# A change to a kernel

A Trainium2 kernel in raw Bass. Each change is traced through the code before it is run; then its result is given, and at the end why.

## The inputs

From the reference program:

~~~python
D_MODEL = 1024
BATCH = 1
SEQ = 256
DEPTH = 2
N_MIXERS = 2
CONV_WIDTH = 3
ATTN_GROUPS = ((128, 1), (512, 4), (2048, 16))
N_GROUPS = len(ATTN_GROUPS)
HEADS_PER_GROUP = 5
HEAD_DIM = 64
ATTN_WIDTH = N_GROUPS * HEADS_PER_GROUP * HEAD_DIM
ROPE_THETA = 10000.0
D_FF = 2816
N_EXPERTS = 8
TOP_K = 2
D_FF_EXPERT = 2816
RMS_EPS = 1e-6
N_EVEN = (DEPTH + 1) // 2
N_ODD = DEPTH // 2
CTX_LEN = 256
GRID_W = 64
N_EVEN_2 = (DEPTH + 1) // 2
N_ODD_2 = DEPTH // 2
EPS = 1e-6
ML_HEADS = 4
ML_DQK = 128
ML_DV = 128
ML_CHUNK = 64
ML_QK_W = ML_HEADS * ML_DQK
ML_W = ML_HEADS * ML_DV
ML_GATES = 4 * ML_HEADS
GLA_HEADS = 4
GLA_DK = 64
GLA_DV = 128
GLA_LR = 16
GLA_TAU = 16.0
GLA_CHUNK = 32
GLA_QK_W = GLA_HEADS * GLA_DK
GLA_W = GLA_HEADS * GLA_DV
MIX_W = ML_W + GLA_W
IN_SIZES = (ML_QK_W, ML_QK_W, ML_W, ML_W, ML_GATES, GLA_QK_W, GLA_QK_W, GLA_W, GLA_W, 2 * GLA_LR)
IN_WIDTH = sum(IN_SIZES)
RW_HEAD = 64
RW_HEADS = D_MODEL // RW_HEAD
RW_DECAY_LR = 64
RW_A_LR = 64
def setup_inputs(seed=0):
    out = dict(first_inputs(seed))
    for name, value in second_inputs(seed + 1).items():
        if name != "x":
            out[name + "_2"] = value
    return out
def setup_inputs(seed=0):
    import zlib
    import numpy as np
    out = dict(_drawn_inputs(seed))
    spreads = {}
    factors = {'ffn_conv_b_2': 6.811,
     'ev_conv_b_2': 33.261,
     'ev_gla_b_2': 4.989,
     'ev_head_g_2': 64.0,
     'rw_w1_2': 8.0,
     'rw_w2_2': 8.0,
     'rw_a0_2': 4.938,
     'rw_a1_2': 5.036,
     'rw_a2_2': 4.935}
    for name, (base, spread) in spreads.items():
        noise = np.random.default_rng([zlib.crc32(name.encode()), seed]).standard_normal(out[name].shape)
        drawn = base * np.exp(spread * noise) if base else spread * noise
        out[name] = jnp.asarray(drawn.astype(out[name].dtype))
    for name, factor in factors.items():
        out[name] = (out[name] * factor).astype(out[name].dtype)
    return out
~~~

## The kernel

This version passes the check below. Parts that the changes do not touch are left out, as marked.

~~~python
import numpy as np
import concourse.bass as bass
from concourse import mybir
F32 = mybir.dt.float32
I32 = mybir.dt.int32
U32 = mybir.dt.uint32
ALU = mybir.AluOpType
ACT = mybir.ActivationFunctionType
AX = mybir.AxisListType
P = 128
D = 1024
KD = D // P
S = 256
T = 2 * S
F = 2816
KF = F // P
# ... lines 17 to 23 left out
LAT = slice(S, T)
CTX = slice(0, S)
GRID_W = 64
CH = 64
# ... lines 28 to 34 left out
    at, out = 0, {}
# ... lines 36 to 42 left out
U_UP, U_DOWN = 22, 11
# ... lines 44 to 46 left out
WIDE = 512
class Signal:
    def __init__(self, nc, name):
        self.sem = nc.alloc_semaphore(name)
        self.base = 0
    def at(self, n):
        return self.base + n
class Share:
    def __init__(self, sem, base):
        self.sem, self.base = sem, base
    def at(self, n):
        return self.base + n
class Link:
    def __init__(self, signal, eng):
        self.s, self.eng, self.n, self.turn, self.per = signal, eng, 0, None, 0
# ... lines 62 to 81 left out
class Kernel:
    def __init__(self, nc, aps):
# ... lines 84 to 86 left out
        self.X = sb("X", [P, KD, T])
        self.H = sb("H", [P, KD, T])
        self.W = sb("W", [P, 16384])
# ... lines 90 to 95 left out
        self.ps = nc.alloc_psum_tensor("ps", [P, 8, 512], F32)
# ... lines 97 to 102 left out
        self.hat = sb("hat", [P, 4, P])
# ... lines 104 to 128 left out
    def shared(self, name, n):
        if name not in self.by_name:
            self.by_name[name] = Signal(self.nc, name)
        s = self.by_name[name]
        s.base += n
        return Share(s.sem, s.base - n)
# ... lines 135 to 149 left out
def parts_of_pairs(unit):
    q, end = 4 * unit, 4 * unit + 4
    while q < end:
        pair, at = divmod(q, KF // 2)
        n = min(end - q, KF // 2 - at)
        yield pair, at, n, q % 4, at + n == KF // 2
        q += n
class Plan:
    def __init__(self, owner, more=0, seven=0, early=0, first=1, paired=None):
        self.product, self.paired = {}, paired
# ... lines 160 to 188 left out
        self.total = n
    def at(self, u):
        return self.place[0, u]
    def beside(self, u):
        i, last = self.place[0, u] + 1, len(self.order)
        while i < last and self.order[i][0] == 1:
            yield i, self.order[i][1]
            i += 1
# ... lines 197 to 199 left out
def refill(k, sp, unit_done, n_units, turn=None, per=0, total_units=None, ahead=None, first=0):
# ... lines 201 to 210 left out
def gemm(k, pe, n_out, kt, rhs, out, before, signals, first=0, turn=None, rounds=0, plan=None, ada=None, ready=None,
         abreast=1, shared_bank=False, more=None):
# ... lines 213 to 216 left out
        at = u if plan is None else plan.at(u)
# ... lines 218 to 233 left out
class Modulation:
    def __init__(self, k, groups, c, width, bank, done=None):
        self.k, self.groups, self.c, self.width, self.bank = k, groups, c, width, bank
        self.done = done or k.mm
        self.units = groups * KD // 4
        self.at = 7 if width == 1 else 22
        part = self.at + 32
        first = 0 if width == 1 else 312
        self.spread = k.spread[:, first:first + KD * part].rearrange("p (k n) -> p k n", k=KD)
# ... lines 243 to 256 left out
class Several:
    def __init__(self, *each):
        self.each = each
        self.units = sum(m.units for m in each)
        self.done = each[0].done if each else None
# ... lines 262 to 266 left out
class Filling:
    def __init__(self, k, ada, place):
        self.k, self.ada, self.place, self.given = k, ada, place, 0
        self.done, self.base = ada.done, ada.done.base
        self.done.base += ada.units
# ... lines 272 to 281 left out
    def wait(self, eng, n=None):
        eng.wait_ge(self.done.sem, self.base + (self.ada.units if n is None else n))
def stage_start(k, ada, rms):
# ... lines 285 to 287 left out
    with nc.Block() as block:
        @block.sync
        def _(sp):
# ... lines 291 to 294 left out
            sp.dma_start(k.X[:, :, LAT], k.a["tokens"][:, :, LAT]).then_inc(k.dma.sem, 16)
# ... lines 296 to 304 left out
        def _(pe):
# ... lines 306 to 311 stand in the diff
            act.activation(k.cs[:, :], k.vec[:, VEC["c"].start:VEC["c2"].stop], ACT.Silu).then_inc(k.act.sem, 1)
            act.wait_ge(k.dma.sem, 48)
            for o in range(KD):
                rms.square(act, o, k.X[:, o, LAT])
# ... lines 316 to 330 left out
class Finish:
    def __init__(self, k, ada, rows, tail, bank=5):
        self.k, self.ada, self.rows, self.tail, self.bank = k, ada, rows, tail, bank
        self.copied, self.turned, self.taken = (k.shared("modulation_" + n, 1) for n in ("copied", "turned", "taken"))
        self.n = ada.width * ada.groups
# ... lines 336 to 346 left out
    def vector(self, dve):
        k = self.k
        link = Link(k.dvel, dve)
        dve.wait_ge(self.turned.sem, self.turned.at(1))
        self.tail(dve, link, k.ps[:, self.bank, 0:4 * self.n].rearrange("p (s o h) -> p o s h", s=4, h=self.ada.width))
        link.close()
        dve.sem_inc(self.taken.sem, 1)
# ... lines 354 to 388 left out
def ada1(k, bank, groups=6, done=None):
    return Modulation(k, groups, 0, 1, bank, done)
def ada2(k, bank, done=None):
    return Modulation(k, 12, 8, 2, bank, done)
class Rms:
    COLUMNS, SPREAD = 4, 5
    def __init__(self, k, name, blocks, at, squares=KD):
        self.k, self.blocks = k, blocks
        self.squares = k.shared(f"{name}_squares", squares)
        self.sums, self.mean, self.root, self.inverse, self.spread = (
            k.shared(f"{name}_{n}", 1) for n in ("sums", "mean", "root", "inverse", "spread"))
        self.own = slice(min(blocks), max(blocks) + 1)
        self.r = k.sm[:, at:at + NB]
        self.first = True
    def add_up(self, pe, x, blocks):
        for n, b in enumerate(blocks):
            mm = pe.matmul(self.k.ps[:, self.COLUMNS, b:b + 1], lhsT=x[:, n * P:(n + 1) * P], rhs=self.k.ones[:, 0:1],
                           start=self.first, stop=True, skip_group_check=True)
            self.first = False
        return mm
    def invert(self, dve):
        own = self.own
        dve.wait_ge(self.sums.sem, self.sums.at(1))
# ... lines 412 to 427 left out
class ContextSums:
    def __init__(self, k):
        self.k = k
        self.tiles = [k.W[:, 12288 + S * i:12288 + S * (i + 1)] for i in range(KD)]
        self.squares, self.added = (k.shared(f"context_{n}", c) for n, c in (("squares", KD), ("added", KD - 1)))
    def scalar(self, act):
        for i in range(KD):
            act.activation(self.tiles[i], self.k.X[:, i, CTX], ACT.Square).then_inc(self.squares.sem, 1)
    def pool(self, pool):
        for i in range(1, KD):
            pool.wait_ge(self.squares.sem, self.squares.at(i + 1))
            if i > 1:
                pool.wait_ge(self.added.sem, self.added.at(i - 1))
            pool.tensor_tensor(self.tiles[0], self.tiles[0], self.tiles[i], ALU.add).then_inc(self.added.sem, 1)
    def tensor(self, pe, rms):
# ... lines 443 to 451 stand in the diff
        if o >= 2:
# ... lines 453 to 467 stand in the diff
    def __init__(self, k, sq, total):
        super().__init__(k, LAT, sq, total)
        self.own = slice(0, NB)
        self.kept = k.sm[:, 420:422]
# ... lines 472 to 477 left out
class EarlyContext:
    def __init__(self, k, scale, shift):
        self.k, self.scale, self.shift = k, scale, shift
        self.tiles = [k.const[:, 3 * P + i * S:3 * P + (i + 1) * S] for i in range(KD - 1)] + [k.reset[:, 0:S]]
        self.normed, self.copied = k.shared("context_normed", KD), k.shared("context_copied", KD)
    def spread(k):
        return k.ps[:, 3, 0:S]
    def vector(self, dve):
        k = self.k
        for i in range(KD):
            dve.tensor_tensor(self.tiles[i], k.X[:, i, CTX], EarlyContext.spread(k), ALU.mult).then_inc(self.normed.sem, 1)
# ... lines 489 to 495 left out
class Ahead(Beside):
    SUMS = 7
    def __init__(self, k, cols, sq, total, xy, yy):
        super().__init__(k, cols, sq, total)
        n = cols.stop - cols.start
        self.cols, self.n = cols, n
        self.crossed, self.cross_sums = k.shared("crossed", 4), k.shared("cross_sums", 1)
        self.xy, self.yy = [x[:, 0:n] for x in xy], [x[:, 0:n] for x in yy]
        self.first_cross = True
    def cross(self, dve, link, o, Y):
        y = Y[:, o, 0:self.n]
        at = 2 if o == 0 else o % 2
# ... lines 508 to 533 left out
    def add_totals(self, pe):
        pe.wait_ge(self.added.sem, self.added.at(KD - 2))
        self.add_up(pe, self.total, self.blocks)
        pe.wait_ge(self.crossed.sem, self.crossed.at(2))
        self.cross_up(pe, self.xy[2], 0)
        self.cross_up(pe, self.yy[2], NB)
    def add_last(self, pe):
        pe.wait_ge(self.squares.sem, self.squares.at(KD))
        self.add_up(pe, self.sq[1], self.blocks).then_inc(self.sums.sem, 1)
        pe.wait_ge(self.crossed.sem, self.crossed.at(3))
        self.cross_up(pe, self.xy[1], 0)
        pe.wait_ge(self.crossed.sem, self.crossed.at(4))
        self.cross_up(pe, self.yy[1], NB).then_inc(self.cross_sums.sem, 1)
class Weighed(Ahead):
    SQUARES = 4
    def __init__(self, k, cols, sq, xy):
        Rms.__init__(self, k, "beside", range(cols.start // P, cols.stop // P), 400)
        self.cols, self.n = cols, cols.stop - cols.start
        self.sq, self.xy = [x[:, 0:self.n] for x in sq], [x[:, 0:self.n] for x in xy]
        self.crossed, self.cross_sums = k.shared("crossed", 2), k.shared("cross_sums", 1)
        self.first_cross = True
        self.weighed, self.weights = k.shared("weighed", KD - 1), k.shared("weights_known", 1)
        self.two = k.sm[:, 424:440].rearrange("p (o n) -> p o n", n=2)
        self.first_weighed = True
# ... lines 558 to 561 left out
    def square(self, act, o, src):
        if o >= self.SQUARES:
            act.wait_ge(self.weighed.sem, self.weighed.at(o - self.SQUARES + 1))
        act.activation(self.sq[o % self.SQUARES], src, ACT.Square).then_inc(self.squares.sem, 1)
    def add_up_weighed(self, pe, o):
        if o == 0:
            pe.wait_ge(self.weights.sem, self.weights.at(1))
        pe.wait_ge(self.squares.sem, self.squares.at(o + 1))
# ... lines 570 to 573 left out
        mm.then_inc(self.weighed.sem if o < KD - 1 else self.sums.sem, 1)
# ... lines 575 to 579 left out
        at = 2 if o == 0 else o % 2
# ... lines 581 to 591 left out
    def add_totals(self, pe):
        pe.wait_ge(self.crossed.sem, self.crossed.at(1))
        self.cross_up(pe, self.xy[2], 0)
    def add_last(self, pe):
        self.add_up_weighed(pe, KD - 1)
        pe.wait_ge(self.crossed.sem, self.crossed.at(2))
        self.cross_up(pe, self.xy[1], 0).then_inc(self.cross_sums.sem, 1)
class Norm:
    def __init__(self, k, cols, scale, shift, rms):
        self.k, self.cols, self.scale, self.shift, self.rms = k, cols, scale, shift, rms
# ... lines 602 to 608 stand in the diff
        self.rms.invert(dve)
        for i in range(KD):
            dve.tensor_tensor(k.H[:, i, cols], k.X[:, i, cols], k.ps[:, Rms.SPREAD, cols], ALU.mult).then_inc(self.normed.sem, 1)
# ... lines 612 to 621 left out
class AfterY(Norm):
    PARTS, BY_POOL, OWN = (0, 1, 3, 2, 5, 4, 7, 6), (3, 5, 7), (0, 1, 2, 4, 6)
    def __init__(self, k, cols, scale, shift, before, Y):
        super().__init__(k, cols, scale, shift, Rms(k, "after", range(cols.start // P, cols.stop // P), 404, squares=0))
        self.rms.SPREAD = 7
        self.before, self.Y, self.n = before, Y, cols.stop - cols.start
        self.part, self.changed, self.odd = k.shared("part", KD), k.shared("changed", KD - 3), k.shared("odd_changed", 3)
        self.sums_of_x, self.tail = k.sm[:, 408:412], k.sm[:, 412:416]
# ... lines 630 to 633 left out
    def vector(self, dve, then=lambda i: None, later=0):
        k, cols, Y, before, rms = self.k, self.cols, self.Y, self.before, self.rms
# ... lines 636 to 638 left out
        dve.wait_ge(before.sums.sem, before.sums.at(1))
# ... lines 640 to 655 left out
        def change(i):
            dve.wait_ge(self.part.sem, self.part.at(self.PARTS.index(i) + 1))
            dve.tensor_tensor(k.X[:, i, cols], k.X[:, i, cols], Y[:, i, 0:self.n], ALU.add).then_inc(self.changed.sem, 1)
        def scaled(i):
# ... lines 660 to 663 left out
            dve.tensor_tensor(k.H[:, i, cols], k.X[:, i, cols], k.ps[:, rms.SPREAD, cols], ALU.mult).then_inc(self.normed.sem, 1)
# ... lines 665 to 681 left out
        k, cols = self.k, self.cols
# ... lines 683 to 695 left out
class AfterFirst(Norm):
    def __init__(self, k, early, scale, shift, pairs, g):
        super().__init__(k, LAT, scale, shift, Rms(k, "after", range(NB), 404, squares=2 * KD))
        self.early = early
        self.g, self.pairs = g, pairs
        self.paired, self.first_spread, self.changed = k.shared("paired", 1), k.shared("first_spread", 1), k.shared("changed", KD)
        self.before = k.sm[:, 400:404]
        self.six, self.context, self.part = k.sm[:, 402:408], k.sm[:, 420:422], k.sm[:, 416:418]
        self.sums_of_x = k.sm[:, 408:412]
    def tensor(self, pe, beside):
        k, rms = self.k, self.rms
# ... lines 707 to 712 left out
        rms.blocks = (2, 3)
# ... lines 714 to 721 left out
    def vector(self, dve):
        k, rms, part = self.k, self.rms, self.part
# ... lines 724 to 726 left out
        total = self.pairs[0]
# ... lines 728 to 754 left out
    def scalar(self, act):
        k, rms = self.k, self.rms
        for i in range(KD):
            act.activation(self.pairs[i][:, 0:S], k.X[:, i, LAT], ACT.Square).then_inc(rms.squares.sem, 1)
            act.activation(self.pairs[i][:, S:2 * S], k.X[:, i, LAT], ACT.Square, scale=self.g(i)).then_inc(rms.squares.sem, 1)
# ... lines 760 to 767 left out
def norm1(k, i, rms):
    m = k.mod1
    return Norm(k, LAT, lambda t, h: m[:, i, 8 + t:9 + t], lambda t, h: m[:, i, t:t + 1], rms)
# ... lines 771 to 773 left out
class Gate:
    def __init__(self, k, layer, which, cols):
        self.k, self.layer, self.which, self.cols = k, layer, which, cols
        self.g = k.sm[:, 0:16].rearrange("p (t h) -> p t h", h=2)
        self.known = k.shared("gate_known", 1)
        self.halves = [(h, c) for h, c in enumerate((CTX, LAT)) if c.start >= cols.start and c.stop <= cols.stop]
    def vector(self, dve):
        v = 3 * self.which + 2
        dve.tensor_tensor(self.g, self.k.mod2[:, self.layer, v * 8:v * 8 + 8, :],
                          self.k.v("norm_g2", self.layer * 32 + (2 * self.which + 1) * 8, 8).unsqueeze(2).to_broadcast([P, 8, 2]),
                          ALU.mult).then_inc(self.known.sem, 1)
# ... lines 785 to 790 left out
def stage_last(k, Y, rms):
    scaled, out_ready, stored = k.shared("part", KD), k.shared("changed", KD), k.dma
    with k.nc.Block() as block:
        @block.sync
        def _(sp):
            for i in range(KD):
                sp.wait_ge(out_ready.sem, out_ready.at(i + 1))
                sp.dma_start(k.a["out"][:, i, :], k.X[:, i, LAT]).then_inc(stored.sem, 16)
# ... lines 799 to 805 stand in the diff
            rms.take_root(act)
        @block.vector
        def _(dve):
            rms.invert(dve)
            for i in range(KD + 1):
                if i < KD:
                    dve.tensor_tensor(Y[:, i, 0:S], Y[:, i, 0:S], k.ps[:, Rms.SPREAD, LAT], ALU.mult).then_inc(scaled.sem, 1)
                if i:
                    dve.wait_ge(scaled.sem, scaled.at(i))
                    dve.tensor_tensor(k.X[:, i - 1, LAT], k.X[:, i - 1, LAT], Y[:, i - 1, 0:S], ALU.add).then_inc(out_ready.sem, 1)
CONV_ORDER = [o for i in range(8) for o in (16 + i, 8 + i)] + list(range(8))
def stage_conv_in(k, ada, pre):
# ... lines 818 to 822 left out
    unit_done, out_done, signals, total = p.unit_done, p.out_done, p.signals, p.total
# ... lines 824 to 838 left out
    with nc.Block() as block:
        @block.sync
        def _(sp):
            refill(k, sp, unit_done, 12)
            sp.dma_start(k.X[:, :, CTX], k.a["tokens"][:, :, CTX]).then_inc(k.dma.sem, 16)
# ... lines 844 to 846 left out
        def _(pe):
# ... lines 848 to 852 left out
            def sums_done(u):
                pe.wait_ge(k.dve.sem, k.dve.at(done["S4", u] if u > 1 else done["T4", 0]))
# ... lines 855 to 871 left out
        def _(dve):
# ... lines 873 to 878 left out
            def outputs(u):
                dve.wait_ge(k.act.sem, k.act.at(done["first", u]))
                dve.wait_ge(k.dve.sem, k.dve.at(done["C12", u]))
# ... lines 882 to 910 left out
def stage_out_residual(k, x, gate, rms, finishes, context=None):
    nc = k.nc
    unit_done, out_done, signals, total = plan([i // KD for i in range(8 * KD)])
    with nc.Block() as block:
# ... lines 915 to 918 left out
        def _(pe):
            def before(o):
# ... lines 921 to 923 left out
                    pe.wait_ge(k.dve.sem, k.dve.at(o - 3))
# ... lines 925 to 930 stand in the diff
                if o % 2 == 0 and o // 2 < len(finishes):
                    finishes[o // 2].vector(dve)
                dve.wait_ge(k.mm.sem, k.mm.at(out_done[o]))
                dve.scalar_tensor_tensor(k.X[:, o, LAT], k.ps[:, o % 4, 0:S], gate(o), k.X[:, o, LAT],
                                         ALU.mult, ALU.add).then_inc(k.dve.sem, 1)
        @block.scalar
        def _(act):
            if context:
                context.scalar(act)
            for finish in finishes:
                finish.scalar(act)
            for o in range(8):
                act.wait_ge(k.dve.sem, k.dve.at(o + 1))
                rms.square(act, o, k.X[:, o, LAT])
# ... lines 945 to 952 left out
class Seven:
    P1, P6, P7, P5, P2, P4, P3 = range(1, 8)
    FIRST, SEVENTH, FIFTH, SIXTH = 0, 1, 2, 3
    def __init__(self, k, plan, B, n, at, done):
# ... lines 957 to 959 left out
        free = [at]
# ... lines 961 to 963 left out
        self.T = [None] + [take(4 * h).rearrange("p (k t) -> p k t", k=4) for _ in range(4)]
        self.S = [take(4 * WIDE).rearrange("p (s n) -> p s n", s=4) for _ in range(2)]
# ... lines 966 to 969 left out
    def quarter(self, u):
        w = self.k.ring[:, self.k.slot(self.plan.at(u)), :]
        return lambda a, b: w[:, WIDE * (2 * a + b - 3):WIDE * (2 * a + b - 2)]
# ... lines 973 to 977 left out
        k, S, T, B, done = self.k, self.S[u % 2], self.T, self.B, self.done
        A = self.quarter(u)
# ... lines 980 to 985 left out
        after = lambda name, u: pe.wait_ge(k.dve.sem, k.dve.at(done[name, u]))
# ... lines 987 to 1005 left out
        k, T, B, done = self.k, self.T, self.B, self.done
# ... lines 1007 to 1012 left out
    def sums(self, dve, u):
        k, S, done = self.k, self.S[u % 2], self.done
        A = self.quarter(u)
# ... lines 1016 to 1023 left out
        dve.wait_ge(k.dve.sem, k.dve.at(done["S2", u]))
# ... lines 1025 to 1036 left out
    def late(self, dve, u):
        k, h = self.k, self.h
        self.product_done(dve, u, self.P4)
# ... lines 1040 to 1045 stand in the diff
    def __init__(self, k, plan, A, T, sums, x1, u2, u3, v, c, banks, done):
        self.k, self.plan, self.A, self.h, self.done = k, plan, A, S // 2, done
        self.T1, self.T2, self.T4 = (T[n * self.K2:(n + 1) * self.K2] for n in range(3))
        self.sums_at, self.x1, self.u2, self.u3, self.v, self.c, self.banks = sums, x1, u2, u3, v, c, banks
    def B(self, a, b):
        return lambda kk: self.A[:, (a - 1) * self.K2 + kk, (b - 1) * self.h:b * self.h]
    def quarter(self, u):
        return super().quarter(self.plan.paired + u)
# ... lines 1054 to 1061 left out
        eng.wait_ge(self.k.mm.sem, self.k.mm.at(self.plan.product["pair", pair] + n))
    def unit_over(self, eng, u):
        eng.wait_ge(self.k.mm.sem, self.k.mm.at(self.plan.unit_done[self.plan.at(self.plan.paired + u)]))
    def products(self, pe, u, bank_free, after=lambda pair, n: None):
        k, A = self.k, self.quarter(u)
        S2, S3, S4 = self.sums_at[u % 2]
        self.landed(pe, u)
        for pair, first, n, q, ends in parts_of_pairs(u):
# ... lines 1070 to 1103 left out
        k, kk, A, h = self.k, f % self.K2, self.A, self.h
# ... lines 1105 to 1113 left out
    def token_sums_order(f):
        kk = f % Paired.K2
# ... lines 1116 to 1134 stand in the diff
        dve.tensor_tensor(S4, A(1, 2), S2, ALU.subtract).then_inc(k.dve.sem, 1)
    LOWER = ("U2", "U3", "V", "C22", "C21")
# ... lines 1137 to 1157 left out
def stage_swiglu(k, i, ada, pre, rms, finish):
# ... lines 1159 to 1162 left out
    unit_done, out_done, signals, total = p.unit_done, p.out_done, p.signals, p.total
    A = k.W[:, 0:KF * S].rearrange("p (o t) -> p o t", o=KF)
    sil = k.W[:, KF * S:(KF + 2) * S].rearrange("p (o t) -> p o t", o=2)
    n_units, last = U_DOWN, KD // 2 - 1
# ... lines 1167 to 1172 left out
    for u in range(1, KF):
        for where, name, v in [(below, *x) for x in Paired.token_sums_order(u - 2)] * (u > 1) + \
                [(done, name, u) for name in ("U2", "U3", "C22")] + [(done, "A", u - 1)] * (u > 1) + \
                ([(done, s, u + 1) for s in ("S1", "S3", "S2", "S4")] if u + 1 < KF else [(below, s, 0) for s in Paired.SUMS]) + \
                [(done, "C21", u), (done, "C12", u)]:
            n += 1
            where[name, v] = n
        done["x1", u], done["half", u - 1], done["first", u] = 3 * u - 2, 3 * u - 1, 3 * u
    done["x1", 1], done["half", 0] = 2, 1
# ... lines 1182 to 1194 stand in the diff
    acts = done["half", KF - 1] = 3 * KF - 2
    below.update({("first", pair): acts + pair + 1 for pair in range(last + 1)})
    dves = n + len(by_dve)
# ... lines 1198 to 1200 left out
    paired = Paired(k, p, A, pieces, [[seven.S[b][:, m, :] for m in range(3)] for b in range(2)],
                    seven.x1[0], seven.u2[0], seven.u3[0], seven.x1[1], seven.up, (5, 4, 7, 0, 1, 3, 2), below)
    with nc.Block() as block:
# ... lines 1204 to 1207 left out
        def _(pe):
# ... lines 1209 to 1213 left out
            def sums_done(u):
                pe.wait_ge(k.dve.sem, k.dve.at(done["S4", u] if u > 1 else done["T4", 0]))
# ... lines 1216 to 1219 left out
            def bank_free(pair, n):
                if pair:
                    paired.bank_read(pe, pair - 1, n)
                elif n == paired.P5:
                    pe.wait_ge(k.act.sem, k.act.at(done["first", KF - 1]))
                elif n == paired.P4:
                    pe.wait_ge(k.dve.sem, k.dve.at(done["C21", KF - 1]))
                elif n == paired.P3:
                    pe.wait_ge(k.dve.sem, k.dve.at(done["C12", KF - 1]))
            for u in range(n_units):
                if u == n_units - 1:
                    finish.tensor(pe)
# ... lines 1232 to 1237 stand in the diff
            h = S // 2
            def second_half(u):
                act.wait_ge(k.dve.sem, k.dve.at(done["C12", u]))
# ... lines 1241 to 1249 left out
                    act.wait_ge(k.dve.sem, k.dve.at(done["A", u - 2]))
# ... lines 1251 to 1264 left out
        def _(dve):
# ... lines 1266 to 1281 left out
            for u in range(1, KF):
# ... lines 1283 to 1287 left out
                if u + 1 < KF:
                    seven.sums(dve, u + 1)
                else:
                    paired.sums(dve, 0)
# ... lines 1292 to 1295 left out
            paired.sums(dve, 1)
            def update(o, cols, src):
# ... lines 1298 to 1310 stand in the diff
                    paired.lower(dve, pair, lower)
# ... lines 1312 to 1314 left out
                    if pair < last:
                        paired.second_half(dve, pair, upper[:, h:S])
                        paired.made(dve, "C12", pair)
                        update(a, whole, upper)
                    else:
                        paired.made(dve, "C11", pair)
                        update(a, slice(0, h), upper[:, 0:h])
                        update(a, slice(h, S), paired.v)
# ... lines 1323 to 1328 stand in the diff
    k.unit += len(p.order)
def stage_attention(k, pre, ada):
    nc = k.nc
    W = k.W
    q = W[:, 0:8 * S].rearrange("p (o t) -> p o t", o=8)
    kT = W[:, 16 * S:24 * S].rearrange("p (o t) -> p o t", o=8)
    V = W[:, 24 * S:24 * S + 2 * D].rearrange("p (b d) -> p b d", b=2)
# ... lines 1336 to 1343 left out
    unit_done, out_done, signals, total = plan(owner)
# ... lines 1345 to 1435 left out
    sums = k.sm[:, 32:62]
# ... lines 1437 to 1559 left out
class Moe:
    def __init__(self, k):
        W = k.W
        self.Ht = W[:, 0:2048].rearrange("p (b d) -> p b d", b=2)
        self.A = W[:, 2048:10496].rearrange("p (f r n) -> p f r n", f=KF, r=3)
# ... lines 1565 to 1568 left out
        free = k.H[:, :, :].rearrange("p k t -> p (k t)")
# ... lines 1570 to 1708 left out
    def __init__(self, k, moe, turn, mm, act, dve, weights, landed):
        self.k, self.moe, self.turn = k, moe, turn
        self.mm, self.act, self.dve = mm, act, dve
        self.weights, self.landed = weights, landed
        W = k.W
        self.A = W[:, 2048:4864].rearrange("p (f n) -> p f n", f=KF)
        self.Hg = W[:, 4864:5888].rearrange("p (k n) -> p k n", k=KD)
        self.Y = W[:, 5888:6912]
        self.pick = W[:, 6912:7168].rearrange("p (b n) -> p b n", b=2)
        self.gated = W[:, 7168:7424].rearrange("p (b n) -> p b n", b=2)
        self.back = W[:, 7424:7680]
        self.G = W[:, 7680:8192].rearrange("p (i f) -> p i f", i=2)
# ... lines 1721 to 1727 left out
        ps = k.ps
# ... lines 1729 to 1820 left out
    ps = k.ps
# ... lines 1822 to 1824 left out
    sem = {n: k.shared("moe_" + n, 0) for n in (
        "picked", "gated", "gathered", "hg", "up", "silu", "g", "turned", "a", "backs", "back", "down",
        "y_act", "y_dve", "given", "x")}
    wait = lambda eng, name, n: eng.wait_ge(sem[name].sem, n)
# ... lines 1829 to 2021 left out
class SecondSlots:
    def __init__(self, k, moe, gate, unit0):
        self.k, self.moe, self.gate, self.unit0 = k, moe, gate, unit0
        self.uses = [len(range(s, EXPERT_UNITS, 4)) for s in range(4)]
        self.side = k.W[:, 8192:16384].rearrange("p (s n) -> p s n", s=4)
# ... lines 2027 to 2031 left out
    def turns(self, eng, body, last=lambda: None):
# ... lines 2033 to 2047 left out
        self.turns(sp, body, last=lambda: sp.sem_inc(k.turns_over, 1))
# ... lines 2049 to 2052 left out
    def vector(self, dve):
        self.turns(dve, lambda t: self.slot(t).vector(
            dve, dve.value_load(self.moe.over[0:1, bass.ds(t, 1)], min_val=0, max_val=2 * NE - 1), self.gate))
class Square:
    def __init__(self, k, cols, Y, gate, rms):
        self.k, self.cols, self.Y, self.gate, self.rms = k, cols, Y, gate, rms
        self.n = cols.stop - cols.start
        self.unit_done, self.out_done, self.signals, self.total = plan([i // KD for i in range(8 * KD)])
    def vector(self, dve):
        k = self.k
        link = Link(k.dvel, dve)
        for o in range(KD - 1):
            dve.wait_ge(k.act.sem, k.act.at(o + 1))
            self.rms.cross(dve, link, o, self.Y)
        link.close()
# ... lines 2068 to 2078 left out
def stage_last_ffn(k, Y, pre, rms):
    nc = k.nc
    layer, cols, n = 1, LAT, S
    A = k.W[:, 0:KF * n].rearrange("p (o t) -> p o t", o=KF)
# ... lines 2083 to 2085 left out
    unit_done, out_done, signals, total = p.unit_done, p.out_done, p.signals, p.total
    down0, n_units, last = 2 * KF, U_DOWN, KD // 2 - 1
    gate = Gate(k, layer, 1, cols)
    by_dve = []
    for f in range(KF + 1):
        if f < KF:
# ... lines 2092 to 2106 stand in the diff
    done = {x: m + 1 for by in (by_dve, by_act) for m, x in enumerate(by)}
    free = lambda at, m: k.W[:, 5632 + at:5632 + at + m]
    sums = [[free(1536 * b + WIDE * m, WIDE) for m in range(3)] for b in range(2)]
    pieces = [free(3584 + m * P, P) for m in range(16)] + [k.H[:, o, half * P:(half + 1) * P] for o in range(KD) for half in range(2)]
    pieces.append(k.const[:, 3 * P:4 * P])
    paired = Paired(k, p, A, pieces, sums, *(free(3072 + m * P, P) for m in range(4)), None, (4, 5, 6, 7, 0, 1, 2), done)
# ... lines 2113 to 2117 left out
    with nc.Block() as block:
# ... lines 2119 to 2122 left out
        def _(pe):
# ... lines 2124 to 2130 left out
            def bank_free(pair, name):
                if pair:
                    paired.bank_read(pe, pair - 1, name)
                elif name in (paired.P4, paired.P2, paired.P3):
                    f = KF - 1 if name == paired.P3 else KF - 2
# ... lines 2136 to 2141 stand in the diff
            gate.vector(dve)
            link = Link(k.dvel, dve)
            for f in range(KF):
# ... lines 2145 to 2156 left out
                        ins.then_inc(k.dve.sem, 1)
# ... lines 2158 to 2176 stand in the diff
                        paired.second_half(dve, pair, upper[:, n // 2:n])
        @block.gpsimd
# ... lines 2179 to 2197 left out
class Halved(Seven):
    def __init__(self, k, plan, done, T, sums, x1, u2, u3, banks, sixth):
        self.k, self.plan, self.h, self.done = k, plan, S, done
        self.T = [None, *T]
        self.S2, self.S3, self.S4 = sums
        self.x1, self.u2, self.u3 = x1, u2, u3
        self.BANKS, self.SIXTH = banks, sixth
# ... lines 2205 to 2221 left out
        k, T = self.k, self.T
        A = self.quarter(u)
# ... lines 2224 to 2242 left out
        k, T = self.k, self.T
# ... lines 2244 to 2252 left out
        k, A = self.k, self.quarter(u)
# ... lines 2254 to 2257 left out
        A = self.quarter(u)
# ... lines 2259 to 2288 left out
class Turned(Halved):
    def __init__(self, k, halved, first, products, unit, homes):
        super().__init__(k, None, halved.done, halved.T[1:], homes[0:3], *homes[3:6], halved.BANKS, halved.SIXTH)
        self.h, self.firstu, self.unit = T, first, unit
        self.product_at = lambda u: products + 7 * (u - first)
    def units(self, u):
        return [self.unit + 2 * (u - self.firstu) + n for n in range(2)]
    def quarter(self, u):
        k = self.k
        w = [k.ring[:, k.slot(n), :] for n in self.units(u)]
        return lambda a, b: w[a - 1][:, (b - 1) * 4 * S:b * 4 * S]
# ... lines 2300 to 2327 left out
def stage_both_ffn(k, Y, ada, pre, rms, finish):
    nc = k.nc
    layer, cols = 0, slice(0, T)
    A = k.W[:, 0:KF * T].rearrange("p (o t) -> p o t", o=KF)
# ... lines 2332 to 2334 left out
    unit_done, out_done, signals, total = p.unit_done, p.out_done, p.signals, p.total
# ... lines 2336 to 2339 left out
    by_dve = [("S3", 1), ("S1", 1), ("S2", 1), ("S4", 1), ("T1", 0), ("T2", 0), ("T4", 0), ("T3", 0)]
# ... lines 2341 to 2354 left out
    B = lambda a, b: k.H[:, 4 * a - 4:4 * a, S * b - S:S * b]
    token_sum = lambda at: k.W[:, at:at + 4 * S].rearrange("p (k t) -> p k t", k=4)
    levels, hat = k.const[:, 3 * P:17 * P], k.hat[:, :, :].rearrange("p a b -> p (a b)")
# ... lines 2358 to 2500 left out
        W = k.W
# ... lines 2502 to 2510 left out
        self.ends = k.sm[:, 128:134].rearrange("p (j n) -> p j n", j=2)
        self.ss, self.rstd = k.sm[:, 160:192], k.sm[:, 192:224]
        self.r = [k.sm[:, 224 + 4 * i:228 + 4 * i] for i in range(2)]
        free = lambda i: W[:, 10240 + i * T:10240 + (i + 1) * T]
        self.rows, self.w2, self.I, self.F, self.e, self.B = (self.gate[:, i, :] for i in range(6))
        self.L = [[free(0), free(1)], [free(2), free(3)]]
def stage_even_project(k, ev, pre, slots):
# ... lines 2518 to 2522 left out
    unit_done, out_done, signals, total = p.unit_done, p.out_done, p.signals, p.total
# ... lines 2524 to 2527 left out
    ps = k.ps
    conv = range(1, 9)
    R = slice(0, 48)
    sem = {n: nc.alloc_semaphore("even_" + n) for n in (
        "w2_in", "rows", "picked", "apart", "la", "abs", "exp", "ln", "conv", "gates", "decays", "turned", "turned_out",
        "dve")}
    B = lambda a, b: k.H[:, 4 * a - 4:4 * a, S * b - S:S * b]
    values = range(un, un + 2)
    by_dve = [(x, u0) for x in ("S3", "S1", "S2", "S4")] + [(x, 0) for x in ("T1", "T2", "T3", "T4")]
# ... lines 2537 to 2558 left out
        blocks = slice(2 * half, 2 * half + 2)
# ... lines 2560 to 2814 left out
class Mix:
    READY = U_SQ
    def __init__(self, k):
        slots = [k.ring[:, k.slot(u), :] for u in range(self.READY, RING)]
        H = k.H[:, :, :].rearrange("p o t -> p (o t)")
# ... lines 2820 to 2824 left out
        self.A = [slots[3][:, 0:1280], slots[4][:, 0:1280]]
        self.Q = [slots[3][:, 1280 + i * 256:1536 + i * 256] for i in range(2)]
        self.mask = slots[3][:, 1792:2048].rearrange("p (z t) -> p z t", z=2)
        self.sq = slots[4][:, 1280:1792]
# ... lines 2829 to 2838 left out
    ps = k.ps
    mx = Mix(k)
    steps = [(j, l, z) for j in range(2) for l in range(8, -1, -1) for z in range(2)]
# ... lines 2842 to 3311 left out
def halves_of(x):
    return [x[:, 0:T], x[:, T:2 * T]]
def block2_even(k, slots, early):
# ... lines 3315 to 3318 left out
    Y = k.W[:, 11264:15360].rearrange("p (o t) -> p o t", o=KD)
# ... lines 3320 to 3334 left out
def stage_rwkv_project(k, pre):
# ... lines 3336 to 3349 left out
    B = lambda u: (lambda a, b: XB[mix(u) % 2][:, 4 * a - 4:4 * a, S * b - S:S * b])
# ... lines 3351 to 3537 left out
class Scan:
    TILES = 8
    SA, U, Y = (3, 4), (5, 6), 7
# ... lines 3541 to 4218 left out
def block2_rwkv(k, pre):
    stage_rwkv_project(k, pre)
    Y = k.W[:, 11264:15360].rearrange("p (o t) -> p o t", o=KD)
    free = halves_of(k.W[:, 15360:16384])
    quarters = [k.W[:, i * T:i * T + S] for i in range(7)]
# ... lines 4224 to 4237 stand in the diff
    x = stage_conv_in(k, second, norm1(k, 0, rms))
# ... lines 4239 to 4245 stand in the diff
    finishes = [finish1(k, fourth, 3, k.W[:, 0:WIDE]), finish2(k, fifth, 0, k.W[:, WIDE:2 * WIDE])]
    context = ContextSums(k)
    stage_out_residual(k, k.H[:, :, LAT], gate(2), rms, finishes, context)
    moe = Moe(k)
    stage_router(k, moe, norm1(k, 3, rms))
# ... lines 4251 to 4392 left out
def kernel(**inputs):
# ... lines 4394 to 4398 left out
    aps = {n: nc.dram_tensor(n, a.shape, mybir.dt.from_np(a.dtype), kind="ExternalInput").ap() for n, a in arrays.items()}
    aps["out"] = nc.dram_tensor("out", (P, KD, S), F32, kind="ExternalOutput").ap()
# ... lines 4401 to 4404 left out
~~~

## The check

Each version is built for the chip and then run in the instruction-level simulator with its race detector on. The run must end, and the outputs must be finite and agree with the reference within bounds. A version can fail by a data race, a semaphore race, a deadlock, NaN or inf, wrong values, a read of memory that it has not written, or a refusal by the build. The simulator fills memory that was never written with NaN and refuses most reads of bytes that still belong to an earlier tile.

## Change 1, to the kernel above

~~~diff
--- before.py
+++ after.py
@@ -306,6 +306,7 @@
             pe.wait_ge(k.dvel.sem, 3)
             for v in range(ada.units):
                 ada.unit(pe, v, v)
+            rms.add_totals(pe)
         @block.scalar
         def _(act):
             act.wait_ge(vec_in.sem, 16)
@@ -443,9 +444,9 @@
         pe.wait_ge(self.added.sem, self.added.at(KD - 1))
         rms.add_up(pe, self.tiles[0], (0, 1))
 class Beside(Rms):
-    def __init__(self, k, cols, sq, total):
+    def __init__(self, k, cols, sq, total, by_pool=KD - 2):
         super().__init__(k, "beside", range(cols.start // P, cols.stop // P), 400)
-        self.added = k.shared("beside_added", KD - 2)
+        self.by_pool, self.added = by_pool, k.shared("beside_added", by_pool)
         n = cols.stop - cols.start
         self.sq, self.total = [x[:, 0:n] for x in sq], total[:, 0:n]
     def square(self, act, o, src):
@@ -453,15 +454,19 @@
             act.wait_ge(self.added.sem, self.added.at(max(1, o - 2)))
         act.activation(self.sq[o % 2], src, ACT.Square).then_inc(self.squares.sem, 1)
     def add(self, pool):
-        for o in range(1, KD - 1):
+        for o in range(1, self.by_pool + 1):
             pool.wait_ge(self.squares.sem, self.squares.at(o + 1))
             if o > 1:
                 pool.wait_ge(self.added.sem, self.added.at(o - 1))
             pool.tensor_tensor(self.total, self.sq[0] if o == 1 else self.total, self.sq[o % 2], ALU.add)\
                 .then_inc(self.added.sem, 1)
-    def add_tiles(self, pe):
-        pe.wait_ge(self.added.sem, self.added.at(KD - 2))
+    def add_totals(self, pe):
+        pe.wait_ge(self.added.sem, self.added.at(self.by_pool))
         self.add_up(pe, self.total, self.blocks)
+        for o in range(self.by_pool + 1, KD - 1):
+            pe.wait_ge(self.squares.sem, self.squares.at(o + 1))
+            self.add_up(pe, self.sq[o % 2], self.blocks)
+    def add_last(self, pe):
         pe.wait_ge(self.squares.sem, self.squares.at(KD))
         self.add_up(pe, self.sq[1], self.blocks).then_inc(self.sums.sem, 1)
 class WithContext(Beside):
@@ -602,7 +607,7 @@
         self.halves = [(h, c) for h, c in enumerate((CTX, LAT)) if c.start >= cols.start and c.stop <= cols.stop]
         self.normed, self.h = k.shared("normed", KD), k.shared("input_ready", KD)
     def tensor(self, pe):
-        self.rms.add_tiles(pe)
+        self.rms.add_last(pe)
         self.rms.to_all(pe)
     def vector(self, dve):
         k, cols = self.k, self.cols
@@ -799,7 +804,7 @@
             sp.wait_ge(stored.sem, stored.at(16 * KD))
         @block.tensor
         def _(pe):
-            rms.add_tiles(pe)
+            rms.add_last(pe)
             rms.to_all(pe)
         @block.scalar
         def _(act):
@@ -925,6 +930,7 @@
                 if o == 7 and context:
                     context.tensor(pe, rms)
             gemm(k, pe, 8, KD, lambda kk: x[:, kk, :], lambda o: k.ps[:, o % 4, 0:S], before, signals)
+            rms.add_totals(pe)
         @block.vector
         def _(dve):
             for o in range(8):
@@ -1040,6 +1046,11 @@
         dve.tensor_tensor(self.bottom(u)[:, 0:h], self.bank(self.SEVENTH), self.u2[u % 2], ALU.add).then_inc(k.dve.sem, 1)
         self.product_done(dve, u, self.P3)
         dve.tensor_tensor(self.top(u), self.bank(self.FIFTH), self.u2[u % 2], ALU.add).then_inc(k.dve.sem, 1)
+def order_of_pairs():
+    for u in range(U_DOWN):
+        ends = [(pair, n) for pair, _first, n, _q, ends in parts_of_pairs(u) if ends]
+        steps = [("sums", u + 1)] * (1 < u + 1 < U_DOWN) + [("join", pair) for pair, _n in ends]
+        yield u, steps[::-1] if ends and ends[0][1] == 1 else steps
 class Paired(Seven):
     P1, P6, P7, P5, P4, P2, P3 = range(1, 8)
     K2 = KF // 2
@@ -1116,19 +1127,13 @@
         return [("T1", kk)] if f < Paired.K2 else [("T2", kk), ("T3", kk), ("T4", kk)]
     SUMS = ("S3", "S1", "S2", "S4")
     def sums(self, dve, u):
-        self.sums_of_outputs(dve, u)
-        self.other_sums(dve, u)
-    def sums_of_outputs(self, dve, u):
         k, A = self.k, self.quarter(u)
-        _S2, S3, _S4 = self.sums_at[u % 2]
+        S2, S3, S4 = self.sums_at[u % 2]
         self.landed(dve, u)
         if u >= 2:
             self.unit_over(dve, u - 2)
         dve.tensor_tensor(S3, A(1, 1), A(2, 1), ALU.subtract).then_inc(k.dve.sem, 1)
         dve.tensor_tensor(A(2, 1), A(2, 1), A(2, 2), ALU.add).then_inc(k.dve.sem, 1)
-    def other_sums(self, dve, u):
-        k, A = self.k, self.quarter(u)
-        S2, _S3, S4 = self.sums_at[u % 2]
         self.made(dve, "S1", u)
         dve.tensor_tensor(S2, A(2, 1), A(1, 1), ALU.subtract).then_inc(k.dve.sem, 1)
         self.made(dve, "S2", u)
@@ -1182,13 +1187,14 @@
     done["C21", 0] = done["C12", 0] = done["A", 0]
     done["first", 0] = 1
     by_dve = Paired.token_sums_order(KF - 2) + [("A", KF - 1)] + Paired.token_sums_order(KF - 1) + [(x, 1) for x in Paired.SUMS]
-    for u in range(n_units):
-        if 1 < u + 1 < n_units:
-            by_dve += [(x, u + 1) for x in Paired.SUMS]
-        for pair, _first, _n, _q, ends in parts_of_pairs(u):
-            if ends:
-                by_dve += [(x, pair) for x in Paired.LOWER] + [("X", 2 * pair + 1), ("C11", pair)]
-                by_dve += [("C12", pair), ("X", 2 * pair)] if pair < last else [("X11", pair), ("XV", pair), ("X", 2 * pair)]
+    for _u, steps in order_of_pairs():
+        for step, n_step in steps:
+            if step == "sums":
+                by_dve += [(x, n_step) for x in Paired.SUMS]
+                continue
+            pair = n_step
+            by_dve += [(x, pair) for x in Paired.LOWER] + [("X", 2 * pair + 1), ("C11", pair)]
+            by_dve += [("C12", pair), ("X", 2 * pair)] if pair < last else [("X11", pair), ("XV", pair), ("X", 2 * pair)]
     below.update({x: n + m + 1 for m, x in enumerate(by_dve)})
     done["A", KF - 1] = below["A", KF - 1]
     below.update({("A", f): done["A", f] for f in range(KF)})
@@ -1232,6 +1238,7 @@
                 paired.products(pe, u, bank_free)
                 for place, v in p.beside(KF + u):
                     ada.unit(pe, place, v)
+            rms.add_totals(pe)
         @block.scalar
         def _(act):
             pre.scalar(act)
@@ -1298,13 +1305,10 @@
                 x = k.X[:, o, LAT][:, cols]
                 dve.scalar_tensor_tensor(x, src, m[:, i, 16 + o:17 + o], x, ALU.mult, ALU.add).then_inc(k.dve.sem, 1)
             h, whole = S // 2, slice(0, S)
-            for u in range(n_units):
-                if 1 < u + 1 < n_units:
-                    paired.sums(dve, u + 1)
-                if u == n_units - 2:
-                    finish.vector(dve)
-                for pair, _first, _n, _q, ends in parts_of_pairs(u):
-                    if not ends:
+            for u, steps in order_of_pairs():
+                for step, pair in steps:
+                    if step == "sums":
+                        paired.sums(dve, pair)
                         continue
                     a, b = 2 * pair, 2 * pair + 1
                     upper, lower = paired.c
@@ -1323,6 +1327,8 @@
                         paired.product_done(dve, pair, paired.P3)
                         paired.made(dve, "XV", pair)
                         update(a, slice(h, S), paired.of(paired.P3))
+                if u == n_units - 2:
+                    finish.vector(dve)
     k.mm.base += total
     k.act.base += acts + last + 1
     k.dve.base += dves
@@ -2092,15 +2098,11 @@
             by_dve.append(("conv", f))
         if f > 0:
             by_dve += [("A", f - 1)] + Paired.token_sums_order(f - 1)
-        if f in (KF - 2, KF - 1):
-            by_dve += [(x, 0) for x in Paired.SUMS[2 * (f - KF + 2):2 * (f - KF + 3)]]
-    by_dve += [(x, 1) for x in Paired.SUMS]
-    for u in range(n_units):
-        if 1 < u + 1 < n_units:
-            by_dve += [(x, u + 1) for x in Paired.SUMS]
-        for pair, _first, _n, _q, ends in parts_of_pairs(u):
-            if ends:
-                by_dve += [(x, pair) for x in (*Paired.LOWER, "C11", "C12")]
+        if f >= KF - 2 and f < KF:
+            by_dve += [(x, f - KF + 2) for x in Paired.SUMS]
+    for _u, steps in order_of_pairs():
+        for step, x_step in steps:
+            by_dve += [(x, x_step) for x in (Paired.SUMS if step == "sums" else (*Paired.LOWER, "C11", "C12"))]
     by_act = [("gelu", f) for f in range(KF)]
     for pair in range(last + 1):
         by_act += [("first", pair), ("Y", 2 * pair + 1), ("Y", 2 * pair)]
@@ -2136,6 +2138,7 @@
                     paired.made(pe, "conv" if name != paired.P2 else "A", f)
             for u in range(n_units):
                 paired.products(pe, u, bank_free)
+            rms.add_totals(pe)
         @block.vector
         def _(dve):
             pre.vector(dve)
@@ -2158,19 +2161,16 @@
                 if f > 0:
                     up(dve, f - 1)
                     paired.token_sums(dve, f - 1)
-                if f == KF - 2:
-                    paired.sums_of_outputs(dve, 0)
-                elif f == KF - 1:
-                    paired.other_sums(dve, 0)
+                if f >= KF - 2:
+                    paired.sums(dve, f - KF + 2)
             up(dve, KF - 1)
             link.close()
             paired.token_sums(dve, KF - 1)
-            paired.sums(dve, 1)
-            for u in range(n_units):
-                if 1 < u + 1 < n_units:
-                    paired.sums(dve, u + 1)
-                for pair, _first, _n, _q, ends in parts_of_pairs(u):
-                    if ends:
+            for _u, steps in order_of_pairs():
+                for step, pair in steps:
+                    if step == "sums":
+                        paired.sums(dve, pair)
+                    else:
                         upper, lower = Y[:, 2 * pair, 0:n], Y[:, 2 * pair + 1, 0:n]
                         paired.lower(dve, pair, lower)
                         paired.first_half(dve, pair, upper[:, 0:n // 2])
@@ -4224,14 +4224,14 @@
     rms = Weighed(k, LAT, quarters[0:4], quarters[4:7])
     stage_rwkv(k, Square(k, LAT, Y, Gate(k, 1, 0, LAT), rms))
     pre = AfterY(k, LAT, *parts2(k, 1, 1), rms, Y)
-    rms = Beside(k, LAT, free, k.hat[:, :, :].rearrange("p a b -> p (a b)"))
+    rms = Beside(k, LAT, free, k.hat[:, :, :].rearrange("p a b -> p (a b)"), by_pool=KD - 3)
     stage_last_ffn(k, Y, pre, rms)
     stage_last(k, Y, rms)
 def block1(k):
     gate = lambda i: (lambda o: k.mod1[:, i, 16 + o:17 + o])
     first, second, third, fourth = ada1(k, 6, 4), ada1(k, 6, 8), ada1(k, 6), ada1(k, 7, done=k.between)
     fifth = ada2(k, 6, done=k.between)
-    beside = lambda at: Beside(k, LAT, halves_of(k.W[:, at:at + 2 * T]), k.W[:, at + 2 * T:at + 3 * T])
+    beside = lambda at, by_pool=KD - 2: Beside(k, LAT, halves_of(k.W[:, at:at + 2 * T]), k.W[:, at + 2 * T:at + 3 * T], by_pool)
     rms = beside(10240)
     stage_start(k, first, rms)
     finish_alone(k, finish1(k, first, 0, k.W[:, 0:WIDE]))
@@ -4239,7 +4239,7 @@
     finish = finish1(k, second, 1, k.W[:, 0:WIDE], late=0)
     rms = beside(10240)
     stage_out_residual(k, x, gate(0), rms, [finish])
-    pre, rms = norm1(k, 1, rms), beside(6144)
+    pre, rms = norm1(k, 1, rms), beside(6144, KD - 3)
     stage_swiglu(k, 1, third, pre, rms, finish1(k, third, 2, k.W[:, 15360:15360 + WIDE], bank=6))
     stage_attention(k, norm1(k, 2, rms), Several(fourth, fifth))
     rms = WithContext(k, halves_of(k.W[:, 10240:10240 + 2 * T]), k.W[:, 10240 + 2 * T:10240 + 3 * T])
~~~

### Trace

1. The diff, in order.
 - `stage_start`: PE gains `rms.add_totals(pe)` after the ada units. PSUM bank 4 (`COLUMNS = 4`), semaphores `beside_added` and `beside_squares`.
 - `Beside`: new `by_pool`; `add` runs `by_pool` trips; `add_tiles` is split into `add_totals` and `add_last`.
 - `Norm.tensor` and `stage_last` PE: `add_last` only.
 - `stage_out_residual` PE: `add_totals` after the gemm.
 - New `order_of_pairs`, which yields sums and joins per unit.
 - `Paired.sums`: two halves merged.
 - `stage_swiglu`: `by_dve`, the DVE loop and the place of `finish.vector`; PE gains `add_totals` after all products.
 - `stage_last_ffn`: sums 0 and 1 at f = 20 and 21; `by_dve` likewise; PE gains `add_totals` after all products.
 - Call sites: `by_pool=KD - 3` for the `rms` of `stage_swiglu` and of `stage_last_ffn`.

2. Square ring with `by_pool` = 5. Can a square overwrite a tile still wanted? `square` waits `self.added.at(max(1, o - 2))`. Writes: o=2 into sq[0] after added 1; o=4 into sq[0] after added 2; o=7 into sq[1] after added 5. Pool trip 5 reads sq[1] and gives added 5, so o=7 is satisfiable and safe. o=6 goes to sq[0] after added 4, and Pool trip 4 was its last reader. `add_totals` then takes `range(6, 7)`: it waits squares 7 and reads sq[0]. `add_last` waits squares 8 and reads sq[1]. Squares 0..7 are each counted once. With `by_pool` = 6 the range is `range(7, 7)`, empty. No hang or lost term.

3. Method resolution. `Ahead` and `Weighed` define their own `add_totals` and `add_last`. `Weighed` skips `Beside.__init__`, so it lacks `by_pool`, but its printed `add_totals` does not use it. `WithContext` passes three arguments and gets 6. Closed.

4. Accumulation flags in bank 4. For a `Beside` over LAT, `start=self.first` is true only for column 2 (LAT is blocks 2 and 3), or for column 0 when the context sums come first. The Trainium skill's PSUM page says a first matmul clears the bits of the whole bank in the written quadrants, and a later one overwrites where clear and adds where set. Column 3 therefore overwrites, and later adds accumulate. `add_last` in the next block finds the bits set provided nothing starts a group in bank 4 between. `finish_alone` has default `bank=5`. Closed on the printed lines.

5. `stage_start` and `stage_out_residual`. The gemm there writes `k.ps[:, o % 4, 0:S]`, banks 0..3; the finishes use other banks by default. Bank 4 holds nothing else in the printed lines. Where `k.ones` is written lies in left-out lines, so its order against the new early read is not shown.

6. `order_of_pairs`. Pairs hold 11 quarters: pair 0 ends at q=10 (unit 2, n=3), pair 1 at q=21 (unit 5, n=2), pair 2 at q=32 (unit 8, n=1), pair 3 at q=43 (unit 10, n=4). Only unit 8 reverses: join 2, then sums 9. Could that hang? Join 2 needs unit 8's products, which need sums 8, issued at u=7. PE's unit 9 needs sums 9, which comes after join 2 on DVE. No cycle. At u=9 there is no join, so `finish.vector` still comes after sums 10 and before join 3. It waits on `finish.tensor`, which PE issues before the products of unit 10. Closed. The same generator drives `by_dve`, so counts and instructions agree.

7. `stage_last_ffn` sums. `f >= KF - 2 and f < KF` gives SUMS 0 at f=20 and SUMS 1 at f=21, after the token sums of f-1. The code issues `paired.sums(dve, f - KF + 2)` at the same places. Counts agree. Sums 1 now precede `up(dve, KF - 1)`; the ring slots and `landed` are left out, so nothing is concluded there.

8. Bank 4 at the end of `stage_swiglu`. Who else uses it? `Paired` gets banks `(5, 4, 7, 0, 1, 3, 2)` and `P1, P6, P7, P5, P4, P2, P3 = range(1, 8)`. Does position n-1 serve name n? `bank_free` confirms it: P5 waits for "first" (`FIRST` = 0, fourth entry 0); P4 waits for C21 (`SEVENTH` = 1, fifth entry 1); P3 waits for C12 (`FIFTH` = 2, seventh entry 2). Hence P6 stands in bank 4. For pair 3 it is completed in unit 10 and consumed by DVE in join 3. The later sums in `LOWER` ("U2" first) need it.

9. What orders the new write after that read? PE runs `paired.products` for u=10, then `add_totals`: `pe.wait_ge(self.added.sem, self.added.at(self.by_pool))` with 5, then a start matmul into `ps[:, 4, 2:3]`. Added 5 needs squares 6. Updates give two X columns per pair, `("X", 2 * pair + 1)` and `("X", 2 * pair)`, so six squares are the six columns of pairs 0, 1 and 2. Pair 2 is joined at unit 8; pair 3's U2 is issued by DVE at u=10, after those updates. Added 5 can thus be reached before DVE reads pair 3's P6.

10. Does another wait cover it? `bank_free` covers reads of `pair - 1` only, so for pair 3 it proves pair 2's reads. Sums 10, which PE needs for unit 10, precede join 3 on DVE. `finish.tensor` precedes the products. The second wait of `add_totals`, squares 7, needs X column 7, which does come after U2 and C21; but it stands after `self.add_up(pe, self.total, self.blocks)`, so it does not protect that write. With `by_pool` = 6 the first wait would itself have required square 7, after pair 3's lower half. The value 5 removes that edge. Previously the matmul stood in the following block.

11. Does the footprint really meet? The write covers 128 partitions and columns 2 and 3 of bank 4. P6 holds an output of width `h` = 128 columns in that bank. Even at disjoint columns, the PSUM page states that TensorE writing and VectorE reading one bank and quadrant together raises `PSUM_COLLISION`. The bytes overlap, too, for an output that starts at column 0. Issue order on PE gives nothing towards DVE's read.

12. `stage_last_ffn` has the same shape: banks `(4, 5, 6, 7, 0, 1, 2)` put P1 in bank 4. Its reader is ACT's `("first", 3)`, which `by_act` places after `("Y", 4)`, the sixth output. Added 5 again covers only pairs 0..2, so `add_up(total)` is not ordered after that read either. This is a later repeat of step 10.

13. Weighing. The square ring, the pair order and the counts close. The first fault in program order is in `stage_swiglu`: PE's early total into bank 4, ordered only by added 5, against DVE's read of pair 3's P6. The overlap on a given schedule depends on timing, and wrong values would be the silent form, but the missing order holds on every schedule and the race detector should report it first. The forecast is a data race on PSUM bank 4.

Verdict before the run: it fails with a data race (chance of passing: 12 in 100).

### Result

The version failed with a data race.

~~~text
PsumBankConflict: PSUM bank conflict (core 0): PE WRITE(ps) and the earlier DVE READ(ps) both use PSUM bank 4, partitions 0-31, and nothing orders them: the earlier instruction is DVE instruction #506 and engine PE is only synchronized with DVE instructions through #502.
Prior Instruction I-3715 : DVE TensorTensor wait:S[act_done]>=91 out=[dt.float32@W_set+14080:[[16384, 128], [1, 128]]] in=[dt.float32@ps_set+2048:[[4096, 128], [1, 128]], dt.float32@W_set+13824:[[16384, 128], [1, 128]]] op=AluOpType.add  update:S[dve_done]++1
Current Instruction I-2700 :  PE Matmult wait:S[beside_added]>=17 out=[dt.float32@ps_set+2050:[[4096, 128], [1, 1]]] in=[dt.float32@const_set+128:[[2336, 128], [1, 1]], dt.float32@W_set+7168:[[16384, 128], [1, 128]]] start_tensor_calc=True stop_tensor_calc=True tile_size=(128, 128) tile_position=(0, 0) 
~~~

## Trying a fix

Steps 9 and 10 found it: DVE #506 reads `ps_set+2048`, pair 3's P6; PE's Matmult writes `ps_set+2050` after `beside_added>=17`, with PE synchronized only through DVE #502. Waiting for the last pair's bank reader is needed, also for P1 in `stage_last_ffn` (step 12).

~~~diff
--- before.py
+++ after.py
@@ -1239,4 +1239,5 @@
                 for place, v in p.beside(KF + u):
                     ada.unit(pe, place, v)
+            paired.bank_read(pe, last, paired.P6)
             rms.add_totals(pe)
         @block.scalar
@@ -2139,4 +2140,5 @@
             for u in range(n_units):
                 paired.products(pe, u, bank_free)
+            paired.bank_read(pe, last, paired.P1)
             rms.add_totals(pe)
         @block.vector
~~~

`bank_read` is the wait that `bank_free` already uses before a later pair reuses a bank; with `last` it should cover pair 3's reader. PE has issued all products by then, so neither wait should close a cycle, and no count changes. The body of `bank_read` is left out, and it may lack an entry for the last pair. Later stages, not reached before, may hide another fault. A pass is the likelier outcome. Chance of passing: 82 in 100.

The patched version passed the check.

The run confirms that the order now suffices under the check; the patched version was not run on a chip. The wait for `P6` cures the reported fault, and both waits keep early totals, giving up only the start of the total before pair 3's bank reader is done. The body of `bank_read` is left out, so its cover is inferred from its printed uses. The `stage_last_ffn` wait guards a place that no run reported or tested alone. That it is needed there, as the try says, is not shown: the scalar engine's squares in that stage stand in left-out lines.

## Why change 1 failed

The rule that decides the case is on the Trainium skill's PSUM page: two engines may not use one bank and quadrant at the same time, so something has to order them.

In the kernel before the change, `add_tiles` ran in the following block and waited for added 6, which needs squares 7.

A chip can be harmed: the page gives `PSUM_COLLISION` and wrong reads for TensorE writing against VectorE reading, and the write also lands on a column being read.

The trace in hindsight. The forecast was right, and by the real cause: steps 8 to 10 hold. Two asides are inexact, and neither bears on the fault. Step 3 says that `WithContext` passes three arguments, but its printed call passes four (`k, LAT, sq, total`); `by_pool` still takes its default of 6. Step 4 gives the default `bank=5` to `finish_alone`, but the printed default is that of `Finish`.

The result settles step 11's doubt: the bytes do overlap. Step 12's second place, `stage_last_ffn`, was not reported. Its claim that the total is not ordered after the read of P1 goes beyond the printed lines: if the scalar engine issues the sixth square after `("first", 3)`, added 5 covers that read. Steps 5 and 7 left points open on left-out lines, and the patched version passes with those parts of the change unaltered.

To carry over. When a PE accumulation is moved earlier into a block whose products still use its PSUM bank, find the last reader of that bank in the quadrants that the accumulation writes, and check that a wait before the first matmul covers it. Lowering a count such as `by_pool` can remove the very wait that would have supplied that order.
